# A change to a kernel

A Trainium2 kernel in raw Bass. Each change is traced through the code before it is run; then its result is given, and at the end why.

## The inputs

From the reference program:

~~~python
D_MODEL = 1024
BATCH = 1
SEQ = 2048
DEPTH = 2
GRID_W = 64
CTX_LEN = 256
HEAD_DIM = 64
N_Q_HEADS = 12
N_KV_HEADS = 4
Q_PER_KV = N_Q_HEADS // N_KV_HEADS
ATTN_W = N_Q_HEADS * HEAD_DIM
KV_W = N_KV_HEADS * HEAD_DIM
ROPE_THETA = 10000.0
ROPE_PAIRS = HEAD_DIM // 4
Q_BLOCK = 128
N_FGROUPS = 4
FGROUP_W = 64
FNET_W = N_FGROUPS * FGROUP_W
EVEN_MIX_W = ATTN_W + FNET_W
EVEN_IN_W = 2 * ATTN_W + 2 * KV_W + 2 * FNET_W
EVEN_SPLITS = [ATTN_W, 2 * ATTN_W, 2 * ATTN_W + KV_W, 2 * ATTN_W + 2 * KV_W, 2 * ATTN_W + 2 * KV_W + FNET_W]
MLSTM_HEADS = 4
MLSTM_HEAD_DIM = 256
MLSTM_W = MLSTM_HEADS * MLSTM_HEAD_DIM
CHUNK = 128
N_GATES = 4 * MLSTM_HEADS
ODD_IN_W = 5 * MLSTM_W + N_GATES
ODD_SPLITS = [MLSTM_W, 2 * MLSTM_W, 3 * MLSTM_W, 4 * MLSTM_W, 5 * MLSTM_W]
N_EVEN = (DEPTH + 1) // 2
N_ODD = DEPTH // 2
ALPHA = (2.0 * DEPTH) ** 0.25
BETA = (8.0 * DEPTH) ** -0.25
EPS = 1e-6
kernel_name = 'hybrid_gqa_fnet_mlstm_prefix_dit'
_drawn_inputs = setup_inputs
def setup_inputs(seed: int = 0) -> dict:
    key = jax.random.key(seed)
    ks = jax.random.split(key, 17)
    nrm = lambda k, shape, std: jax.random.normal(k, shape, jnp.float32) * std
    lin = jnp.linspace(3.0, 6.0, MLSTM_HEADS, dtype=jnp.float32)
    zer = jnp.zeros((MLSTM_HEADS,), jnp.float32)
    gate_base = jnp.concatenate([zer, lin, zer, lin])
    return {
        'x': nrm(ks[0], (BATCH, SEQ, D_MODEL), 1.0),
        'c': nrm(ks[1], (BATCH, D_MODEL), 1.0),
        'ctx': nrm(ks[2], (BATCH, CTX_LEN, D_MODEL), 1.0),
        'c_ctx': nrm(ks[3], (D_MODEL,), 1.0),
        'ada_w': nrm(ks[4], (DEPTH, D_MODEL, 3 * D_MODEL), 0.5 * D_MODEL ** -0.5),
        'ada_b': nrm(ks[5], (DEPTH, 3 * D_MODEL), 0.02),
        'post_ln_gain': 1.0 + nrm(ks[6], (DEPTH, D_MODEL), 0.02),
        'post_ln_bias': nrm(ks[7], (DEPTH, D_MODEL), 0.02),
        'even_w_in': nrm(ks[8], (N_EVEN, D_MODEL, EVEN_IN_W), D_MODEL ** -0.5),
        'even_q_gain': 1.0 + nrm(ks[9], (N_EVEN, HEAD_DIM), 0.02),
        'even_k_gain': 1.0 + nrm(ks[10], (N_EVEN, HEAD_DIM), 0.02),
        'even_f_gain': 1.0 + nrm(ks[11], (N_EVEN, N_FGROUPS, FGROUP_W), 0.02),
        'even_w_fmix': nrm(ks[12], (N_EVEN, N_FGROUPS, FGROUP_W, FGROUP_W), FGROUP_W ** -0.5),
        'even_w_out': nrm(ks[13], (N_EVEN, EVEN_MIX_W, D_MODEL), BETA * EVEN_MIX_W ** -0.5),
        'odd_w_in': nrm(ks[14], (N_ODD, D_MODEL, ODD_IN_W), D_MODEL ** -0.5),
        'odd_gate_bias': gate_base + nrm(ks[15], (N_ODD, N_GATES), 0.1),
        'odd_w_out': nrm(ks[16], (N_ODD, MLSTM_W, D_MODEL), BETA * MLSTM_W ** -0.5),
    }
def setup_inputs(seed=0):
    import zlib
    import numpy as np
    out = dict(_drawn_inputs(seed))
    spreads = {}
    factors = {'even_q_gain': 8.0, 'even_k_gain': 8.0, 'even_f_gain': 21.807}
    for name, (base, spread) in spreads.items():
        noise = np.random.default_rng([zlib.crc32(name.encode()), seed]).standard_normal(out[name].shape)
        drawn = base * np.exp(spread * noise) if base else spread * noise
        out[name] = __import__('jax').numpy.asarray(drawn.astype(out[name].dtype))
    for name, factor in factors.items():
        out[name] = (out[name] * factor).astype(out[name].dtype)
    return out
~~~

## The kernel

This version passes the check below. Parts that the changes do not touch are left out, as marked.

~~~python
from contextlib import ExitStack
import numpy as np
import concourse.bass as bass
from concourse import mybir
F32 = mybir.dt.float32
F32R = mybir.dt.float32r
ALU = mybir.AluOpType
ACT = mybir.ActivationFunctionType
AX = mybir.AxisListType
P = 128
D = 1024
KD = D // P
SEQ, CTX = 2048, 256
T = SEQ + CTX
NT = T // P
CT = CTX // P
LT = SEQ // P
GRID_W = 64
HD = 64
NQ, NKV = 12, 4
QPK = NQ // NKV
QW, KVW, FW = NQ * HD, NKV * HD, 256
MH, MD = 4, 256
W0_COLS = 2560
W1_COLS = 5 * D
CH = 512
# ... lines 27 to 33 left out
    def __init__(self, nc):
        self.nc, self.stack, self.all, self.sems = nc, ExitStack(), ExitStack(), []
    def sb(self, name, shape, dt=F32):
        return self.stack.enter_context(self.nc.sbuf_tensor(name, shape, dt))
    def ps(self, name, shape=(P, 512)):
        return self.stack.enter_context(self.nc.psum_tensor(name, list(shape), F32))
    def sem(self, name, count=None):
        new = [self.nc.alloc_semaphore(name if count is None else f"{name}{i}") for i in range(count or 1)]
        self.sems += new
        return new[0] if count is None else new
# ... lines 44 to 55 left out
    def __init__(self, eng, sem, base=0):
        self.eng, self.sem, self.base, self.n = eng, sem, base, 0
    def did(self, ins):
        ins.then_inc(self.sem, 1)
        self.n += 1
    def wait(self):
        self.eng.wait_ge(self.sem, self.base + self.n)
class Modulation:
    def __init__(self, nc, m, tag, a, s, chunks, nbuf, nacc):
        self.nc, self.a, self.s, self.chunks, self.nbuf, self.nacc = nc, a, s, chunks, nbuf, nacc
        self.pieces = [(l, c, h) for l, c in chunks for h in range(2)]
        self.turns = [c < 4 for l, c in chunks]
        self.sil, self.sel = m.sb(tag + "sil", [P, KD, 32]), m.sb(tag + "sel", [P, 34])
        self.wbuf, self.bias = m.sb(tag + "w", [P, nbuf, KD // 2, CH]), m.sb(tag + "bias", [1, 2, CH])
        self.rows, self.grow = m.sb(tag + "rows", [P, CH]), m.sb(tag + "grow", [2, CH])
        self.acc = [m.ps(tag + f"acc{i}") for i in range(nacc)]
        self.pcol, self.prow = m.ps(tag + "pcol"), m.ps(tag + "prow")
        self.ld, self.b_ld, self.const = m.sem(tag + "ld", nbuf), m.sem(tag + "b_ld", 2), m.sem(tag + "const")
        self.mm, self.out, self.col_mm, self.row_mm = (m.sem(tag + x) for x in ("mm", "acc_out", "col_mm", "row_mm"))
        self.row_out, self.stored, self.done = m.sem(tag + "row_out"), m.sem(tag + "stored"), m.sem(tag + "done")
    def load(self, eng, i):
        l, c, h = self.pieces[i]
        if i >= self.nbuf:
            eng.wait_ge(self.mm, i - self.nbuf + 1)
        src = self.a["ada_w"][l, h * 512:(h + 1) * 512, c * CH:(c + 1) * CH]
        eng.dma_start(self.wbuf[:, i % self.nbuf], src.rearrange("(k p) n -> p k n", p=P)).then_inc(self.ld[i % self.nbuf], 16)
        if h == 0:
            n = i // 2
            if n >= 2:
                eng.wait_ge(self.mm, 2 * n - 2)
            eng.dma_start(self.bias[:, n % 2, :], self.a["ada_b"][l:l + 1, c * CH:(c + 1) * CH]).then_inc(self.b_ld[n % 2], 16)
# ... lines 87 to 176 left out
def split_mm(nc, out, s_hi, s_lo, m_hi, m_lo, start, stop):
    nc.tensor.matmul(out, s_hi, m_hi, start=start, stop=False)
    nc.tensor.matmul(out, s_hi, m_lo, start=False, stop=False)
    return nc.tensor.matmul(out, s_lo, m_hi, start=False, stop=stop)
def projections(nc, m, a, s, keep, layer):
    L0 = layer == 0
# ... lines 183 to 191 left out
    K, RING, NST, NACC, PIECES, NX = len(steps), 2, 3, 3, 2, 3
    by_act = [c == 0 or (L0 and c >= GATED) for c, _ in steps]
    KP = KD // PIECES
    mod = keep["mod"]
    hall = m.sb(tag + "hall", [P, KD, NT, P])
    h_hi, h_lo = m.sb(tag + "h_hi", [P, RING, KD, P], F32R), m.sb(tag + "h_lo", [P, RING, KD, P], F32R)
    wst = m.sb(tag + "wst", [P, KP, CH])
    whi, wlo = m.sb(tag + "whi", [P, 2, KD, CH], F32R), m.sb(tag + "wlo", [P, 2, KD, CH], F32R)
    stage = m.sb(tag + "stage", [P, NST, NAR if L0 else CH])
    x = m.sb(tag + "x", [P, NX, D])
    stats, mv, rstd = m.sb(tag + "stats", [P, 2, 2, 6]), m.sb(tag + "mv", [P, 2, 2]), m.sb(tag + "rstd", [P, 2, 1])
    half, eps, warm = m.sb(tag + "half", [P, 1]), m.sb(tag + "eps", [P, 1]), m.sb(tag + "warm", [P, 1])
    tp = [m.ps(tag + f"tp{i}", (P, 2, 512)) for i in range(2)]
# ... lines 205 to 218 stand in the diff
    hi_done, lo_done, mm_done = m.sem(tag + "hi"), m.sem(tag + "lo"), m.sem(tag + "mm")
    out_done, out_act, stored, warm_done = m.sem(tag + "out"), m.sem(tag + "out_act"), m.sem(tag + "stored", NST), m.sem(tag + "warm_d")
    w1_ld, w1_hi, w1_lo = m.sem(tag + "w1_ld"), m.sem(tag + "w1_hi"), m.sem(tag + "w1_lo")
    w1_st = hall[:, 0:KP, NT - 4:, :].rearrange("p k t n -> p k (t n)")
    def evicted(eng, k):
        if by_act[k]:
            eng.wait_ge(out_act, sum(by_act[:k + 1]))
        else:
            eng.wait_ge(out_done, k + 1 - sum(by_act[:k + 1]))
    def staged_out(eng, n):
# ... lines 229 to 236 stand in the diff
        @block.sync
        def _(sp):
            def load_x(n):
# ... lines 240 to 244 left out
            for k, (c, t) in enumerate(steps):
# ... lines 246 to 249 left out
                if not L0 and c == 0:
                    sp.wait_ge(g_out, t + 1)
                    sp.dma_start(s["graw"][:, t * P:(t + 1) * P], gst[:, t % 2, :]).then_inc(g_stored[t % 2], 16)
# ... lines 253 to 261 left out
        def _(act):
            def load_w(j):
                c, i = divmod(j, PIECES)
                src = w_src[i * KP * P:(i + 1) * KP * P, c * CH:(c + 1) * CH].rearrange("(k p) n -> p k n", p=P)
# ... lines 266 to 271 left out
            def split_w(j):
# ... lines 273 to 281 left out
                nc.scalar.activation(whi[:, c % 2, part, :], wst[:], ACT.Copy).then_inc(w_hi, 1)
            def modulate(n):
                staged_out(act, n)
                act.wait_ge(tr_done, n + 1)
                for k in range(KD // 2, KD):
                    ins = nc.scalar.activation(hall[:, k, n, :], tp[n % 2][:, k // 4, (k % 4) * P:(k % 4 + 1) * P],
                                               ACT.Identity, bias=mod[:, layer, 0, n, k:k + 1], scale=mod[:, layer, 1, n, k:k + 1])
                ins.then_inc(hf_act, 1)
            def high(k):
                c, t = steps[k]
                act.wait_ge(hf_dve, t + 1)
# ... lines 293 to 316 stand in the diff
                if k + 1 < K:
                    high(k + 1)
                if c == 0 and t + 2 < NT:
                    modulate(t + 2)
                if by_act[k]:
                    act.wait_ge(mm_done, k + 1)
                    if k >= NST:
                        act.wait_ge(stored[k % NST], 16 * (k // NST))
# ... lines 325 to 330 stand in the diff
                elif c >= GATED:
                    act.wait_ge(mm_done, k + 1)
# ... lines 333 to 341 left out
        def _(pool):
            nc.gpsimd.memset(half[:], -0.5).then_inc(ready, 1)
            nc.gpsimd.memset(eps[:], EPS).then_inc(ready, 1)
            pool.wait_ge(ready, 2)
            def inverse_deviation(n):
                pool.wait_ge(var_done, n + 1)
                nc.gpsimd.tensor_tensor(rstd[:, n % 2, :], mv[:, n % 2, 1:2], eps[:], ALU.add).then_inc(ready, 1)
                pool.wait_ge(ready, n + 3)
                nc.gpsimd.tensor_tensor(rstd[:, n % 2, :], rstd[:, n % 2, :], half[:], ALU.pow).then_inc(rstd_done, 1)
            def low_w(j):
                c, i = divmod(j, PIECES)
                part = slice(i * KP, (i + 1) * KP)
                pool.wait_ge(w_ld, 16 * max(j, 1))
                pool.wait_ge(w_hi, max(j, 1))
                nc.gpsimd.tensor_tensor(wlo[:, c % 2, part, :], wst[:], whi[:, c % 2, part, :].bitcast(F32), ALU.subtract).then_inc(w_lo, 1)
# ... lines 357 to 366 stand in the diff
                    low_w(2)
            for j in range(3, PIECES * NCH):
# ... lines 369 to 439 left out
        def _(pe):
            def turned(n):
# ... lines 442 to 450 left out
            for k, (c, t) in enumerate(steps):
# ... lines 452 to 457 left out
                for i in range(KD):
                    if k == first_of[c] and i % KP == 0:
                        piece_low(pe, PIECES * c + i // KP)
                    mm = split_mm(nc, acc[k % NACC][:], h_hi[:, r, i, :], h_lo[:, r, i, :], whi[:, c % 2, i, :], wlo[:, c % 2, i, :], i == 0, i == KD - 1)
# ... lines 462 to 472 stand in the diff
    if not (isinstance(n, int) and n <= 0):
        eng.wait_ge(sem, base + n)
def over_turns(eng, count, before, body, after=None):
# ... lines 476 to 485 left out
def tile(fn, count, n, p, v, step):
    q = (p + step) % 2
    w = v + (p + step - q) // 2
# ... lines 489 to 495 stand in the diff
    rope = m.sb("hd_rope", [P, NR_RAW, 2, 32])
    table = m.sb("hd_table", [P, 2, 2, 4, 32])
    sq = m.sb("hd_sq", [P, NS, HD])
    ss, rs = m.sb("hd_ss", [P, 2, NS]), m.sb("hd_rs", [P, 2, NS])
    eps, half = m.sb("hd_eps", [P, NS]), m.sb("hd_half", [P, NS])
# ... lines 501 to 503 left out
    un = m.sb("hd_un", [P, 2, FW])
    g4, gf = m.sb("hd_g4", [P, 4, 32]), m.sb("hd_gf", [P, FW])
    qhi, qlo = m.sb("hd_qhi", [P, 2, 2, NPAIR // 2, P], F32R), m.sb("hd_qlo", [P, 2, 2, NPAIR // 2, P], F32R)
    rows = m.sb("hd_rows", [P, T // 2], F32R)
    tq = [m.ps(f"hd_tq{i}", (P, 2, 512)) for i in range(2)]
    tk = m.ps("hd_tk")
    gain_ld, fgain_ld, ld, v_ld = m.sem("hd_gain_ld"), m.sem("hd_fgain_ld"), m.sem("hd_ld", NR_RAW), m.sem("hd_v_ld")
    fixed_done, g_done, gf_done, table_done = (m.sem("hd_" + x) for x in ("fixed", "g", "gf", "table_done"))
# ... lines 512 to 515 left out
    stored, un_stored = m.sem("hd_stored", 2), m.sem("hd_un_stored", 2)
    mod = Modulation(nc, m, "hm_", a, s, [(0, 4), (0, 5)] + [(1, c) for c in range(6)], 2, 1)
    PIECES = len(mod.pieces)
    three = lambda t: t[:, :, 0:NPAIR // 2 * P].rearrange("p b (i n) -> p b i n", n=P)
    four = lambda t: t[:].rearrange("p (h n) -> p h n", n=P)
    with nc.Block() as block:
        @block.sync
        def _(sp):
            def load(n):
                sp.dma_start(raw[:, n % NR_RAW, :], s["proj0"][n * P:(n + 1) * P, 0:C_GATE]).then_inc(ld[n % NR_RAW], 16)
                sp.dma_start(rope[:, n % NR_RAW], a["rope"][n * P:(n + 1) * P]).then_inc(ld[n % NR_RAW], 16)
            def store(n):
# ... lines 528 to 530 left out
                for e in range(2):
                    for w, part in enumerate((qhi, qlo)):
                        sp.dma_start(pairs[e, w, :, :, n * P:(n + 1) * P],
                                     part[e * HD:(e + 1) * HD, n % 2].rearrange("p b i n -> p (b i) n").bitcast(F32)).then_inc(stored[n % 2], 16)
# ... lines 535 to 540 stand in the diff
            for n in range(NT):
                if n + 1 < PIECES:
                    mod.load(sp, n + 1)
                if n:
                    store(n - 1)
                if n + NR_RAW < NT:
                    sp.wait_ge(sq_done, n + 1)
                    sp.wait_ge(px_done, 2 * n + 2)
                    sp.wait_ge(un_done, NU * (n + 1))
# ... lines 550 to 724 left out
def attention(nc, m, a, s, keep, kres, vres, tag, q0, nq, nb, nk):
    W = nq * P
    NP, NB = nk // 2, QPK * nb
    LAT = NP > 1
    TOTAL = NKV * NB
    RING, QB = 6, 2 if LAT else TOTAL
# ... lines 731 to 733 left out
    NS = len(spans)
    NX = nq * NS
# ... lines 736 to 760 left out
    stored = m.sem(tag + "stored", 2)
# ... lines 762 to 767 left out
        V = NB // 2
# ... lines 769 to 781 left out
    with nc.Block() as block:
# ... lines 783 to 789 left out
            def load(n, p):
                h = n // nb
                cols = bass.ds((q0 + (n % nb) * nq) * P, W)
                sp.dma_start(qa[:, p, :].bitcast(F32), s["q"][bass.ds(h, 1), :, cols].rearrange("h p n -> p (h n)")).then_inc(q_ld[p], 16)
                sp.dma_start(qb[0:HD, p, :].bitcast(F32), s["q"][bass.ds(h, 1), 0:HD, cols].rearrange("h p n -> p (h n)")).then_inc(q_ld[p], 16)
# ... lines 795 to 895 left out
            def add(n, p, i):
                dve.wait_ge(e_done, n * NP + IN_DVE[i + 1] + 1)
                if i == 0:
                    if not (fixed(n) and n == 0):
                        dve.wait_ge(comb_done, n)
                    V.tensor_tensor(acc_d[:], e[:, pair(p, 0)], e[:, pair(p, 1)], ALU.add).then_inc(add_d, 1)
                else:
                    dve.wait_ge(add_d, n * 2 + i)
                    V.tensor_tensor(acc_d[:], acc_d[:], e[:, pair(p, IN_DVE[i + 1])], ALU.add).then_inc(add_d, 1)
# ... lines 905 to 945 left out
        def _(pe):
# ... lines 947 to 1025 left out
            if LAT:
                for j in range(NP - C, NP):
                    values(NKV - 1, n, 1, j)
                folded(n, 1)
            else:
                values(NKV - 1, n, n, 0)
# ... lines 1032 to 1167 stand in the diff
    tag = f"mo{layer}_"
    t0 = 0 if L0 else CT
    N = NT - t0
    whi, wlo = out_weights.whi, out_weights.wlo
    x_src = a["x"] if L0 else s["x1"]
# ... lines 1173 to 1182 left out
    stats, mv, rstd, half = m.sb(tag + "stats", [P, 2, 6]), m.sb(tag + "mv", [P, 2]), m.sb(tag + "rstd", [P, 1]), m.sb(tag + "half", [P, 1])
# ... lines 1184 to 1187 left out
    mm_done, chain, var_done, rstd_done = m.sem(tag + "mm"), m.sem(tag + "chain"), m.sem(tag + "var"), m.sem(tag + "rstd_d")
    nrm_done, fin_done, stored, ready, h_sum = m.sem(tag + "nrm"), m.sem(tag + "fin"), m.sem(tag + "stored", 2), m.sem(tag + "ready"), m.sem(tag + "hsum")
    acc_out = m.sem(tag + "acc_out")
    first = lambda n: isinstance(n, int) and n == 0
    with nc.Block() as block:
# ... lines 1193 to 1223 left out
            def high_part(n, p, v):
                act.wait_ge(tr_done, n + 1)
                if not (isinstance(n, int) and n < 2):
                    act.wait_ge(mm_done, n - 1)
                nc.scalar.activation(y_hi[:, p], tp[p][:].rearrange("p a (k n) -> p (a k) n", n=P), ACT.Copy).then_inc(hi_done, 1)
# ... lines 1229 to 1263 left out
        def _(dve):
            K = 3
# ... lines 1266 to 1313 left out
        def _(pe):
            def products(n, p):
# ... lines 1316 to 1318 left out
                for h in range(2):
                    for k in range(KD):
                        mm = split_mm(nc, acc[p][:, h, :], y_hi[:, p, k, :], y_lo[:, p, k, :], whi[:, k, h * CH:(h + 1) * CH], wlo[:, k, h * CH:(h + 1) * CH], k == 0, k == KD - 1)
                mm.then_inc(mm_done, 1)
            def turned(n, p, v):
# ... lines 1324 to 1332 left out
            over_turns(pe, N, lambda: turned(0, 0, 0), body)
    m.end()
def gate_rows(nc, m, a, s, keep, cols, dec):
# ... lines 1336 to 1341 stand in the diff
    tp = [m.ps(f"gr_tp{i}") for i in range(2)]
    ld, ready, v_done, soft = m.sem("gr_ld"), m.sem("gr_ready"), m.sem("gr_v"), m.sem("gr_soft", 2)
    sums_done, small_ld, small_done, cols_ld = m.sem("gr_sums"), m.sem("gr_small_ld"), m.sem("gr_small"), m.sem("gr_cols_ld")
# ... lines 1345 to 1347 left out
    DIR = (slice(0, MH), slice(32, 32 + MH))
    FW_, BW_ = slice(0, 32), slice(32, R)
    end = (slice(P - 1, P), slice(0, 1))
    with nc.Block() as block:
# ... lines 1352 to 1359 stand in the diff
                sp.dma_start(tot[DIR[d], :], cum[d][:, end[d]]).then_inc(small_ld, 16)
                sp.dma_start(amax[DIR[d], :], cmax[d][:, end[d]]).then_inc(small_ld, 16)
# ... lines 1362 to 1366 left out
            for d in range(2):
                sp.dma_start(s["dec"][d * MH:(d + 1) * MH, :], decr[DIR[d], :]).then_inc(dec_stored, 16)
            sp.wait_ge(dec_stored, 32)
            sp.dma_start(dec[:], s["dec"].rearrange("r c -> (r c)").unsqueeze(0).broadcast_to([P, 2 * MH * NT])).then_inc(dec_ld, 16)
            for d in range(2):
                sp.wait_ge(big_done, d + 1)
                sp.dma_start(s["mrow"][d * MH:(d + 1) * MH, :].rearrange("h (c n) -> (h c) n", n=P), big[d][:]).then_inc(m_stored, 16)
            sp.wait_ge(m_stored, 32)
            sp.wait_ge(dec_ld, 16)
        @block.gpsimd
# ... lines 1377 to 1386 stand in the diff
                nc.scalar.activation(tmp[d][:], tmp[d][:], ACT.Exp, scale=-1.0).then_inc(soft[d], 1)
            for d in range(2):
# ... lines 1389 to 1393 left out
            for d in range(2):
                for t, sc in ((wgt[d], 1.0), (itr[d], 1.0), (low[d], -1.0)):
                    n += 1
                    act.wait_ge(arg_done, n)
                    nc.scalar.activation(t[:], t[:], ACT.Exp, scale=sc).then_inc(exp_done, 1)
        @block.vector
        def _(dve):
            c = Steps(dve, v_done)
            V = nc.vector
# ... lines 1403 to 1416 stand in the diff
                V.tensor_copy(itr[d][:, 0:1], cum[d][:, end[d]]).then_inc(sums_done, 1)
            dve.wait_ge(small_ld, 64)
            dve.wait_ge(ready, 9)
            for dst, src in ((tot_t, tot), (amax_t, amax)):
# ... lines 1421 to 1430 left out
            V.tensor_tensor(decr[:], m_in[:], m_last[:], ALU.subtract).then_inc(small_done, 1)
# ... lines 1432 to 1439 left out
            for d in range(2):
                dve.wait_ge(tr_done, d + 1)
                src = tp[d][:, 0:NQT * HC].rearrange("p (q r) -> p q r", q=NQT)
# ... lines 1443 to 1453 left out
def mlstm(nc, m, a, s, keep, cols, dec, out_weights):
    VC, RING, NVW = MD + 2, 3, 3
# ... lines 1456 to 1472 left out
    ld = [[m.sem(f"ml_ld{d}{p}") for p in range(2)] for d in range(2)]
# ... lines 1474 to 1477 left out
    stored = [m.sem(f"ml_stored{i}") for i in range(RING)]
# ... lines 1479 to 1482 left out
    NC, NU = len(ctx_units), len(units)
    fresh = [v < TURNS // 2 for v, *_ in units]
    before = [sum(fresh[:u]) for u in range(NU + 1)]
# ... lines 1486 to 1494 left out
            def load(d, p, c, latent):
                rows = slice(c * P, (c + 1) * P)
                sp.dma_start(kb[:, d, p, :], s["proj1"][rows, C1_K:C1_K + D]).then_inc(ld[d][p], 16)
                if latent:
                    sp.dma_start(qb[:, d, p, :], s["proj1"][rows, C1_Q:C1_Q + D]).then_inc(ld[d][p], 16)
                    sp.dma_start(bound[:, d, p], s["mrow"][d * MH:(d + 1) * MH, rows].unsqueeze(0).broadcast_to([P, MH, P])).then_inc(ld[d][p], 16)
                sp.dma_start(vb[:, d, p, :, 0:MD], s["proj1"][rows, C1_V:C1_V + D].rearrange("p (h n) -> p h n", n=MD)).then_inc(ld[d][p], 16)
# ... lines 1502 to 1690 left out
def laid_out(x, c, ctx, c_ctx, ada_w, ada_b, post_ln_gain, post_ln_bias, even_w_in, even_q_gain, even_k_gain,
# ... lines 1692 to 1703 left out
    mix = np.zeros((2, P, P), even_w_fmix.dtype)
    for g in range(4):
        o = (g % 2) * HD
        mix[g // 2, o:o + HD, o:o + HD] = even_w_fmix[0, g]
    a["fmix"] = mix
    a["w_out0"], a["w_out1"] = even_w_out[0], odd_w_out[0]
# ... lines 1710 to 1718 stand in the diff
    return {n: np.ascontiguousarray(np.asarray(v)) for n, v in a.items()}
def tables():
    t = {"ident": np.eye(P)}
    t["mod_sel"] = np.concatenate([np.tile(np.eye(32)[:, 0:2], (4, 1)), np.eye(P)[:, 0:1] * (np.arange(32) < 2)], 1)
# ... lines 1723 to 1731 left out
    for name, length in (("dft_lat", SEQ), ("dft_ctx", CTX)):
        R = length // P
        p, r, mm = np.arange(P)[:, None, None], np.arange(R)[None, :, None], np.arange(P)[None, None, :]
# ... lines 1735 to 1742 left out
def program(nc, a, out):
# ... lines 1744 to 1769 left out
    attention(nc, m, a, s, keep, kres, vres, "ac_", 0, CT, 1, CT)
    m.end()
# ... lines 1772 to 1785 stand in the diff
    gate_rows(nc, m, a, s, keep, cols, dec)
    m.end()
    mlstm(nc, m, a, s, keep, cols, dec, out_weights)
# ... lines 1789 to 1804 left out
~~~

## The check

Each version is built for the chip and then run in the instruction-level simulator with its race detector on. The run must end, and the outputs must be finite and agree with the reference within bounds. A version can fail by a data race, a semaphore race, a deadlock, NaN or inf, wrong values, a read of memory that it has not written, or a refusal by the build. The simulator fills memory that was never written with NaN and refuses most reads of bytes that still belong to an earlier tile. The race detector takes semaphore waits and drains, with what follows from them, as order. Queue order serves between TensorE's matmuls and transposes, except in the row-tile case below; on another engine it does not order a compute instruction's write after an earlier compute instruction's read, whatever the distance. It also counts as data races, when nothing orders them, two engines on one PSUM bank and 32-partition quadrant, reads included; two matmuls from different row tiles of one tiling mode into one bank and quadrant; and two Pool instructions in which different Q7 cores both read or both write the same 16 partitions, the cores being counted from each operand's start partition. A wait on an engine's compute instruction covers its earlier compute instructions. Most reads of SBUF or PSUM bytes last written under another tensor's name are refused, padding included.

## Change 1, to the kernel above

~~~diff
--- before.py
+++ after.py
@@ -205,14 +205,12 @@
     acc = [m.ps(tag + f"acc{i}") for i in range(NACC)]
     if not L0:
         sg = m.sb(tag + "sg", [P, CH])
-        wg_hi, wg_lo = m.sb(tag + "wg_hi", [P, KD, P], F32R), m.sb(tag + "wg_lo", [P, KD, P], F32R)
+        wg = m.sb(tag + "wg", [P, KD, 32])
         gst, gbias = m.sb(tag + "gst", [P, 2, P]), m.sb(tag + "gbias", [P, 1])
         gacc = m.ps(tag + "gacc")
-        g_ld, g_hi, g_lo = m.sem(tag + "g_ld"), m.sem(tag + "g_hi"), m.sem(tag + "g_lo")
+        g_ld = m.sem(tag + "g_ld")
         g_mm, g_out, g_stored = m.sem(tag + "g_mm"), m.sem(tag + "g_out"), m.sem(tag + "g_stored", 2)
         sg_done, sgz_done = m.sem(tag + "sg_done"), m.sem(tag + "sgz_done")
-        wg_st = hall[:, KP:KP + 2, NT - 4:, :]
-        by_tile = lambda w: w[:].rearrange("p (a b) n -> p a b n", a=2)
     x_ld, stats_done, var_done, rstd_done, xn_done = m.sem(tag + "x_ld", NX), m.sem(tag + "stats_d"), m.sem(tag + "var"), m.sem(tag + "rstd_d"), m.sem(tag + "xn")
     ready, tr_done, hf_dve, hf_act = m.sem(tag + "ready"), m.sem(tag + "tr"), m.sem(tag + "hf_dve"), m.sem(tag + "hf_act")
     w_ld, w_hi, w_lo = m.sem(tag + "w_ld"), m.sem(tag + "w_hi"), m.sem(tag + "w_lo")
@@ -229,8 +227,6 @@
         if n == NT - 4:
             eng.wait_ge(w1_lo, 1)
             eng.wait_ge(w1_hi, 1)
-            if not L0:
-                eng.wait_ge(g_lo, 1)
     def piece_low(eng, j):
         eng.wait_ge(w1_lo, 1) if j == 1 else eng.wait_ge(w_lo, j if j else 1)
     with nc.Block() as block:
@@ -293,24 +289,18 @@
                 act.wait_ge(hf_act, t + 1)
                 if k >= RING:
                     act.wait_ge(mm_done, k - RING + 1)
-                    if not L0 and k - RING < NT:
-                        act.wait_ge(g_mm, k - RING + 1)
                 nc.scalar.activation(h_hi[:, k % RING], hall[:, :, t, :], ACT.Copy).then_inc(hi_done, 1)
             act.wait_ge(ready, 2)
             nc.scalar.activation(warm[:], half[:], ACT.Identity).then_inc(warm_done, 1)
             load_w(0)
             load_w(1)
             if not L0:
-                for i in range(2):
-                    act.dma_start(wg_st[:, i], a["w_gate"][i * KP * P:(i + 1) * KP * P].rearrange("(k p) n -> p k n", p=P)).then_inc(g_ld, 16)
+                act.dma_start(wg[:], a["w_gate"].rearrange("(k p) n -> p k n", p=P)).then_inc(g_ld, 16)
                 act.dma_start(gbias[:], a["gate_bias"]).then_inc(g_ld, 16)
             split_w(0)
             modulate(0)
             high(0)
             split_w(1)
-            if not L0:
-                act.wait_ge(g_ld, 48)
-                nc.scalar.activation(by_tile(wg_hi), wg_st, ACT.Copy).then_inc(g_hi, 1)
             modulate(1)
             for k, (c, t) in enumerate(steps):
                 i = k - first_of[c]
@@ -325,6 +315,7 @@
                     nc.scalar.activation(stage[:, k % NST, :], acc[k % NACC][:], ACT.Silu if c else ACT.Copy).then_inc(out_act, 1)
                     if not L0:
                         act.wait_ge(g_mm, t + 1)
+                        act.wait_ge(g_ld, 32)
                         if t >= 2:
                             act.wait_ge(g_stored[t % 2], 16 * (t // 2))
                         nc.scalar.activation(gst[:, t % 2, :], gacc[:, 0:P], ACT.Identity, bias=gbias[:]).then_inc(g_out, 1)
@@ -357,10 +348,6 @@
             inverse_deviation(0)
             inverse_deviation(1)
             low_w(0)
-            if not L0:
-                pool.wait_ge(g_ld, 48)
-                pool.wait_ge(g_hi, 1)
-                nc.gpsimd.tensor_tensor(by_tile(wg_lo), wg_st, by_tile(wg_hi).bitcast(F32), ALU.subtract).then_inc(g_lo, 1)
             for n in range(2, NT):
                 inverse_deviation(n)
                 if n == 8:
@@ -462,11 +449,15 @@
                 mm.then_inc(mm_done, 1)
                 if not L0 and c == 0:
                     if t == 0:
-                        pe.wait_ge(g_lo, 1)
+                        pe.wait_ge(g_ld, 32)
                     else:
                         pe.wait_ge(g_out, t)
-                    for i in range(KD):
-                        mm = split_mm(nc, gacc[:, 0:P], wg_hi[:, i, :], wg_lo[:, i, :], h_hi[:, r, i, :], h_lo[:, r, i, :], i == 0, i == KD - 1)
+                    pe.wait_ge(hf_dve, t + 1)
+                    pe.wait_ge(hf_act, t + 1)
+                    for half in range(2):
+                        for g in range(4):
+                            i = 4 * half + g
+                            mm = nc.tensor.matmul(gacc[32 * g:32 * g + 32, 0:P], wg[:, i, :], hall[:, i, t, :], start=(half == 0), stop=(half == 1))
                     mm.then_inc(g_mm, 1)
     m.end()
 def wait(eng, sem, base, n):
@@ -489,7 +480,7 @@
     if not isinstance(n, int) or 0 <= n + step < count:
         fn(n + step, q, w)
 def heads(nc, m, a, s, keep, kres, vres):
-    NHD, NU, NR_RAW = NQ + NKV, FW // HD, 3
+    NHD, NU, NR_RAW = NQ + NKV, FW // HD, 4
     NS, ND, NPAIR = NHD + NU, NQ + 2 * NKV, NQ // 2
     SPLIT = ((0, NQ), (NQ, NHD))
     raw = m.sb("hd_raw", [P, NR_RAW, C_GATE])
@@ -535,6 +526,7 @@
             load(0)
             load(1)
             load(2)
+            load(3)
             sp.dma_start(mod.sel[:], a["mod_sel"]).then_inc(mod.const, 16)
             sp.dma_start(mod.sil[:], s["sil"]).then_inc(mod.const, 16)
             mod.load(sp, 0)
@@ -1032,136 +1024,213 @@
                 folded(n - 1, n - 1)
                 folded(n, n)
 class OutWeights:
-    def __init__(self, nc, m, layer, w):
+    def __init__(self, nc, m, layer, w, depth):
         tag = f"ow{layer}_"
-        self.nc, self.w, self.tag = nc, w, tag
+        self.nc, self.w, self.tag, self.depth = nc, w, tag, depth
         self.whi, self.wlo = m.sb(tag + "whi", [P, KD, D], F32R), m.sb(tag + "wlo", [P, KD, D], F32R)
-        self.wst = m.sb(tag + "wst", [P, D])
+        self.wst = m.sb(tag + "wst", [P, depth, D])
     def signals(self, m):
-        self.ld, self.hi, self.lo = (m.sem(self.tag + x) for x in ("ld", "hi", "lo"))
+        self.ld, self.hi, self.lo = m.sem(self.tag + "ld", self.depth), m.sem(self.tag + "hi"), m.sem(self.tag + "lo")
     def load(self, eng, k):
-        eng.wait_ge(self.lo, k)
-        eng.dma_start(self.wst[:], self.w[bass.ds(k * P, P), :]).then_inc(self.ld, 16)
+        if k >= self.depth:
+            eng.wait_ge(self.lo, k - self.depth + 1)
+        eng.dma_start(self.wst[:, k % self.depth], self.w[k * P:(k + 1) * P, :]).then_inc(self.ld[k % self.depth], 16)
     def high_part(self, act, k):
-        act.wait_ge(self.ld, k * 16 + 16)
-        self.nc.scalar.activation(self.whi[:, k, :], self.wst[:], ACT.Copy).then_inc(self.hi, 1)
+        act.wait_ge(self.ld[k % self.depth], k // self.depth * 16 + 16)
+        self.nc.scalar.activation(self.whi[:, k, :], self.wst[:, k % self.depth], ACT.Copy).then_inc(self.hi, 1)
     def low_part(self, pool, k):
         pool.wait_ge(self.hi, k + 1)
-        self.nc.gpsimd.tensor_tensor(self.wlo[:, k, :], self.wst[:], self.whi[:, k, :].bitcast(F32), ALU.subtract).then_inc(self.lo, 1)
+        self.nc.gpsimd.tensor_tensor(self.wlo[:, k, :], self.wst[:, k % self.depth], self.whi[:, k, :].bitcast(F32), ALU.subtract).then_inc(self.lo, 1)
 def fourier(nc, m, a, s, keep, out_weights):
     jobs = ((0, CT, "dft_ctx"), (CT, LT, "dft_lat"))
-    H = LT // 2
+    H, Q = LT // 2, LT // 4
     u = m.sb("fo_u", [P, NT, FW])
     ev, od = m.sb("fo_ev", [P, H - 1, FW]), m.sb("fo_od", [P, H - 1, FW])
+    ep, em, op, om = (m.sb("fo_" + x, [P, Q - 1, FW]) for x in ("ep", "em", "op", "om"))
+    side = m.sb("fo_side", [P, 14, FW])
     z = m.sb("fo_z", [P, H + 1 + 2, 3, FW])
     tabs = [m.sb("fo_" + name, [P, 2, R, P]) for _, R, name in jobs]
     head_tab, mix = m.sb("fo_head", [P, 2, P]), m.sb("fo_mix", [P, 2, P])
-    g12 = m.sb("fo_g", [P, 2, 2, P])
-    yt = m.sb("fo_yt", [P, 2, 4, P])
-    o = m.sb("fo_o", [P, 2, FW])
+    g = m.sb("fo_g", [P, 3, 2, P])
+    yt, back = m.sb("fo_yt", [P, 2, 4, P]), m.sb("fo_back", [P, 2, 4, P])
+    NO = 6
+    o = m.sb("fo_o", [P, NO, FW])
     pg, py, po = m.ps("fo_pg"), [m.ps(f"fo_py{i}") for i in range(2)], [m.ps(f"fo_po{i}") for i in range(2)]
-    ld, chain, z_done = m.sem("fo_ld"), m.sem("fo_chain"), m.sem("fo_z_done")
+    small_ld, u_ld, tab_ld = m.sem("fo_small_ld"), m.sem("fo_u_ld"), m.sem("fo_tab_ld")
+    chain, ctx_done, even_done, odd_done = (m.sem("fo_" + x) for x in ("chain", "ctx", "even", "odd"))
     g_mm, g_done = m.sem("fo_g_mm"), m.sem("fo_g_done")
-    y_mm, y_out, o_mm, o_out, stored = m.sem("fo_y_mm"), m.sem("fo_y_out"), m.sem("fo_o_mm"), m.sem("fo_o_out"), m.sem("fo_stored", 2)
+    y_mm, y_out, back_out, o_mm, o_out, stored = m.sem("fo_y_mm"), m.sem("fo_y_out"), m.sem("fo_back_out"), m.sem("fo_o_mm"), m.sem("fo_o_out"), m.sem("fo_stored", NO)
     out_weights.signals(m)
-    outs = [(j, R, r, (H + 1 + r if j == 0 else min(r, R - r)), j == 1 and r > H) for j, (_, R, _) in enumerate(jobs) for r in range(R)]
+    sums = [(0, 0, H + 1), (0, 1, H + 2)] + [(1, r, r) for r in (0, 8, 4, 2, 6, 1, 3, 5, 7)]
+    turned = [j == 1 and 0 < r < H for j, r, _ in sums]
+    outs = [(y, False) for y in range(2)] + [(y, flip) for y in range(2, len(sums)) for flip in ((False, True) if turned[y] else (False,))]
+    first_out = [next(n for n, (v, _) in enumerate(outs) if v == y) for y in range(len(sums))]
+    ends = [max(n for n, (v, _) in enumerate(outs) if v == y) for y in range(len(sums))]
+    assert len(outs) == NT
     with nc.Block() as block:
         @block.sync
         def _(sp):
-            sp.dma_start(head_tab[:], a["dft_head"].rearrange("c p n -> p c n")).then_inc(ld, 16)
-            sp.dma_start(mix[:], a["fmix"].rearrange("c p n -> p c n")).then_inc(ld, 16)
-            sp.dma_start(u[:], s["un"].rearrange("(t p) n -> p t n", p=P)).then_inc(ld, 16)
-            for tab, (_, _, name) in zip(tabs, jobs):
-                sp.dma_start(tab[:], a[name]).then_inc(ld, 16)
-            for k in range(KD):
+            sp.dma_start(u[:, CT:CT + H], s["un"][CTX:CTX + H * P].rearrange("(t p) n -> p t n", p=P)).then_inc(u_ld, 16)
+            sp.dma_start(head_tab[:], a["dft_head"].rearrange("c p n -> p c n")).then_inc(small_ld, 16)
+            sp.dma_start(mix[:], a["fmix"].rearrange("c p n -> p c n")).then_inc(small_ld, 16)
+            sp.dma_start(tabs[0][:], a["dft_ctx"]).then_inc(small_ld, 16)
+            sp.wait_ge(u_ld, 48)
+            sp.dma_start(tabs[1][:], a["dft_lat"]).then_inc(tab_ld, 16)
+            for k in range(2):
                 out_weights.load(sp, k)
-            for n, (j, R, r, _, _) in enumerate(outs):
+            for n, (y, flip) in enumerate(outs):
+                j, r, _ = sums[y]
+                R = jobs[j][1]
                 sp.wait_ge(o_out, n + 1)
                 rows = s["four"][0:CTX] if j == 0 else s["four"][CTX:T]
-                sp.dma_start(rows.rearrange("(m r) c -> r m c", r=R)[r], o[:, n % 2, :]).then_inc(stored[n % 2], 16)
-            for i in range(2):
-                sp.wait_ge(stored[i], 16 * (len(outs) // 2))
+                sp.dma_start(rows.rearrange("(m r) c -> r m c", r=R)[R - r if flip else r], o[:, n % NO, :]).then_inc(stored[n % NO], 16)
+                if n % 2 and 2 + n // 2 < KD:
+                    out_weights.load(sp, 2 + n // 2)
+            for i in range(NO):
+                sp.wait_ge(stored[i], 16 * (len(outs) // NO))
         @block.gpsimd
         def _(pool):
             for k in range(KD):
                 out_weights.low_part(pool, k)
         @block.vector
         def _(dve):
-            dve.wait_ge(ld, 80)
+            V = nc.vector
             c = Steps(dve, chain)
-            c.did(nc.vector.tensor_tensor(z[:, H + 1, 0, :], u[:, 0], u[:, 1], ALU.add))
-            c.did(nc.vector.tensor_tensor(z[:, H + 2, 0, :], u[:, 0], u[:, 1], ALU.subtract))
+            C1, C2, C3 = (float(np.cos(np.pi * i / 8)) for i in (1, 2, 3))
+            def add(out, x, y, op=ALU.add):
+                c.did(V.tensor_tensor(out, x, y, op))
+            def fused(out, x, k, y, op=ALU.add):
+                c.did(V.scalar_tensor_tensor(out, x, float(k), y, ALU.mult, op))
+            re, im = (lambda r: z[:, r, 0, :]), (lambda r: z[:, r, 1, :])
+            s0, d0, bp, bm, t, t2, bb, gp, gm, h1, h3, w, b, d = (side[:, i] for i in range(14))
+            dve.wait_ge(u_ld, 48)
+            add(re(H + 1), u[:, 0], u[:, 1])
+            V.tensor_tensor(re(H + 2), u[:, 0], u[:, 1], ALU.subtract).then_inc(ctx_done, 1)
             x = u[:, CT:]
-            c.did(nc.vector.tensor_tensor(ev[:], x[:, 1:H], x[:, LT - 1:H:-1], ALU.add))
-            c.did(nc.vector.tensor_tensor(od[:], x[:, 1:H], x[:, LT - 1:H:-1], ALU.subtract))
-            for r in range(H + 1):
-                c.did(nc.vector.tensor_tensor(z[:, r, 0, :], x[:, 0], x[:, H], ALU.add if r % 2 == 0 else ALU.subtract))
-            c.did(nc.vector.memset(z[:, 0:H + 1:H, 1:3, :], 0.0))
-            for i in range(1, H):
-                c.wait()
-                for r in range(H + 1):
-                    co = float(np.cos(2 * np.pi * ((i * r) % LT) / LT))
-                    c.did(nc.vector.scalar_tensor_tensor(z[:, r, 0, :], ev[:, i - 1], co, z[:, r, 0, :], ALU.mult, ALU.add))
-                for r in range(1, H):
-                    si = -float(np.sin(2 * np.pi * ((i * r) % LT) / LT))
-                    if i == 1:
-                        c.did(nc.vector.tensor_scalar(z[:, r, 1, :], od[:, 0], si, None, ALU.mult))
-                    else:
-                        c.did(nc.vector.scalar_tensor_tensor(z[:, r, 1, :], od[:, i - 1], si, z[:, r, 1, :], ALU.mult, ALU.add))
+            add(ev[:], x[:, 1:H], x[:, LT - 1:H:-1])
+            add(s0, x[:, 0], x[:, H])
+            add(d0, x[:, 0], x[:, H], ALU.subtract)
+            add(od[:], x[:, 1:H], x[:, LT - 1:H:-1], ALU.subtract)
             c.wait()
-            nc.vector.tensor_scalar(z[:, 1:H, 2, :], z[:, 1:H, 1, :], -1.0, None, ALU.mult).then_inc(z_done, 1)
+            add(ep[:], ev[:, 0:Q - 1], ev[:, H - 2:Q - 1:-1])
+            add(em[:], ev[:, 0:Q - 1], ev[:, H - 2:Q - 1:-1], ALU.subtract)
+            add(bp, s0, ev[:, Q - 1])
+            add(bm, s0, ev[:, Q - 1], ALU.subtract)
+            add(op[:], od[:, 0:Q - 1], od[:, H - 2:Q - 1:-1])
+            add(om[:], od[:, 0:Q - 1], od[:, H - 2:Q - 1:-1], ALU.subtract)
+            c.wait()
+            add(t2, ep[:, 0], ep[:, 2])
+            add(bb, bp, ep[:, 1])
+            add(t, ep[:, 0], ep[:, 2], ALU.subtract)
+            add(re(4), bp, ep[:, 1], ALU.subtract)
+            fused(gp, em[:, 1], C2, d0)
+            fused(gm, em[:, 1], -C2, d0)
+            c.did(V.tensor_scalar(h1, em[:, 2], C3, None, ALU.mult))
+            c.did(V.tensor_scalar(h3, em[:, 2], -C1, None, ALU.mult))
+            add(w, om[:, 0], om[:, 2])
+            add(im(4), om[:, 2], om[:, 0], ALU.subtract)
+            fused(b, op[:, 1], C2, od[:, Q - 1])
+            fused(d, op[:, 1], C2, od[:, Q - 1], ALU.subtract)
+            c.wait()
+            add(re(0), bb, t2)
+            add(re(8), bb, t2, ALU.subtract)
+            fused(re(2), t, C2, bm)
+            fused(re(6), t, -C2, bm)
+            fused(h1, em[:, 0], C1, h1)
+            fused(h3, em[:, 0], C3, h3)
+            fused(im(2), w, -C2, om[:, 1], ALU.subtract)
+            fused(im(6), w, -C2, om[:, 1])
+            c.did(V.tensor_scalar(s0, op[:, 2], C1, None, ALU.mult))
+            c.did(V.tensor_scalar(d0, op[:, 2], -C3, None, ALU.mult))
+            c.wait()
+            V.tensor_scalar(z[:, 2:H:2, 2, :], z[:, 2:H:2, 1, :], -1.0, None, ALU.mult).then_inc(even_done, 1)
+            add(re(1), gp, h1)
+            add(re(7), gp, h1, ALU.subtract)
+            add(re(3), gm, h3)
+            add(re(5), gm, h3, ALU.subtract)
+            fused(bp, op[:, 0], C3, s0)
+            fused(bm, op[:, 0], C1, d0)
+            c.wait()
+            fused(im(1), bp, -1.0, b, ALU.subtract)
+            add(im(7), b, bp, ALU.subtract)
+            fused(im(3), bm, -1.0, d, ALU.subtract)
+            add(im(5), d, bm, ALU.subtract)
+            c.wait()
+            V.tensor_scalar(z[:, 1:H:2, 2, :], z[:, 1:H:2, 1, :], -1.0, None, ALU.mult).then_inc(odd_done, 1)
             for n in range(len(outs)):
                 dve.wait_ge(o_mm, n + 1)
-                if n >= 2:
-                    dve.wait_ge(stored[n % 2], 16 * (n // 2))
-                nc.vector.tensor_copy(o[:, n % 2, :], po[n % 2][:, 0:FW]).then_inc(o_out, 1)
+                if n >= NO:
+                    dve.wait_ge(stored[n % NO], 16 * (n // NO))
+                V.tensor_copy(o[:, n % NO, :], po[n % 2][:, 0:FW]).then_inc(o_out, 1)
         @block.scalar
         def _(act):
-            for k in range(KD):
+            act.dma_start(u[:, 0:CT], s["un"][0:CTX].rearrange("(t p) n -> p t n", p=P)).then_inc(u_ld, 16)
+            act.dma_start(u[:, CT + H:], s["un"][CTX + H * P:].rearrange("(t p) n -> p t n", p=P)).then_inc(u_ld, 16)
+            act.wait_ge(g_mm, 1)
+            src = pg[:].rearrange("p (c h n) -> p c h n", c=2, h=2)
+            nc.scalar.activation(g[:, 0:2], src, ACT.Copy).then_inc(g_done, 1)
+            nc.scalar.activation(g[:, 2], src[:, 1], ACT.Copy, scale=-1.0).then_inc(g_done, 1)
+            k = 0
+            for y in range(len(sums)):
+                act.wait_ge(y_mm, y + 1)
+                if y >= 2:
+                    act.wait_ge(o_mm, ends[y - 2] + 1)
+                src = py[y % 2][:].rearrange("p (c n) -> p c n", c=4)
+                nc.scalar.activation(yt[:, y % 2], src, ACT.Copy).then_inc(y_out, 1)
+                if turned[y]:
+                    nc.scalar.activation(back[:, y % 2], src[:, :, ::-1], ACT.Copy).then_inc(back_out, 1)
+                if y >= 4 and k < KD:
+                    out_weights.high_part(act, k)
+                    k += 1
+            while k < KD:
                 out_weights.high_part(act, k)
-            act.wait_ge(g_mm, 1)
-            nc.scalar.activation(g12[:], pg[:].rearrange("p (c h n) -> p c h n", c=2, h=2), ACT.Copy).then_inc(g_done, 1)
-            for n in range(len(outs)):
-                act.wait_ge(y_mm, n + 1)
-                if n >= 2:
-                    act.wait_ge(o_mm, n - 1)
-                nc.scalar.activation(yt[:, n % 2], py[n % 2][:].rearrange("p (c n) -> p c n", c=4), ACT.Copy).then_inc(y_out, 1)
+                k += 1
         @block.tensor
         def _(pe):
-            pe.wait_ge(ld, 80)
+            pe.wait_ge(small_ld, 48)
             for c in range(2):
                 for h in range(2):
                     mm = nc.tensor.matmul(pg[:, (2 * c + h) * P:(2 * c + h + 1) * P], head_tab[:, c, :], mix[:, h, :], start=True, stop=True)
             mm.then_inc(g_mm, 1)
-            pe.wait_ge(z_done, 1)
+            pe.wait_ge(ctx_done, 1)
             def mixed(n):
-                pe.wait_ge(y_out, n + 1)
+                y, flip = outs[n]
+                if flip:
+                    pe.wait_ge(back_out, sum(turned[:y + 1]))
+                else:
+                    pe.wait_ge(y_out, y + 1)
                 if n == 0:
-                    pe.wait_ge(g_done, 1)
+                    pe.wait_ge(g_done, 2)
                 if n >= 2:
                     pe.wait_ge(o_out, n - 1)
+                src = back if flip else yt
                 for h in range(2):
                     for c in range(2):
-                        mm = nc.tensor.matmul(po[n % 2][:, h * P:(h + 1) * P], yt[:, n % 2, 2 * h + c, :], g12[:, c, h, :], start=(c == 0), stop=(c == 1))
+                        mm = nc.tensor.matmul(po[n % 2][:, h * P:(h + 1) * P], src[:, y % 2, 2 * h + c, :], g[:, 2 if flip and c else c, h, :], start=(c == 0), stop=(c == 1))
                 mm.then_inc(o_mm, 1)
-            for n, (j, R, r, slot, conj) in enumerate(outs):
-                if n >= 2:
-                    pe.wait_ge(y_out, n - 1)
+            for y, (j, r, slot) in enumerate(sums):
+                if y == 2:
+                    pe.wait_ge(tab_ld, 16)
+                    pe.wait_ge(even_done, 1)
+                if y == 7:
+                    pe.wait_ge(odd_done, 1)
+                if y >= 2:
+                    pe.wait_ge(y_out, y - 1)
+                    pe.wait_ge(back_out, sum(turned[:y - 1]))
                 co, si = tabs[j][:, 0, r, :], tabs[j][:, 1, r, :]
                 re, im, nim = (z[:, slot, i, :] for i in range(3))
-                if conj:
-                    im, nim = nim, im
                 for h in range(2):
                     cols = slice(h * P, (h + 1) * P)
                     for c, terms in enumerate((((re, co), (im, si)), ((re, si), (nim, co)))):
-                        if j == 0:
+                        if j == 0 or r in (0, H):
                             terms = terms[:1]
-                        dst = py[n % 2][:, (2 * h + c) * P:(2 * h + c + 1) * P]
+                        dst = py[y % 2][:, (2 * h + c) * P:(2 * h + c + 1) * P]
                         for i, (lhs, rhs) in enumerate(terms):
                             mm = nc.tensor.matmul(dst, lhs[:, cols], rhs, start=(i == 0), stop=(i == len(terms) - 1))
                 mm.then_inc(y_mm, 1)
-                if n:
-                    mixed(n - 1)
+                if y:
+                    for n in range(first_out[y - 1], ends[y - 1] + 1):
+                        mixed(n)
             mixed(len(outs) - 1)
 def mixer_out(nc, m, a, s, keep, layer, out, out_weights):
     L0 = layer == 0
@@ -1336,6 +1405,8 @@
     HC, R, NQT = MH * NT, 36, 4
     grid = lambda n, w=P: [m.sb(f"gr_{n}{d}", [HC, w]) for d in range(2)]
     li, lf, tmp, cum, av, cmax, big, wgt, itr, low = (grid(n) for n in ("li", "lf", "tmp", "cum", "av", "cmax", "big", "wgt", "itr", "low"))
+    parts = [m.sb(f"gr_parts{d}", [HC, 2, 4, P]) for d in range(2)]
+    f_sum, i_sum = m.sem("gr_f_sum", 2), m.sem("gr_i_sum", 2)
     m_in_c, m_last_c = grid("m_in_c", 1), grid("m_last_c", 1)
     small = lambda n: m.sb("gr_" + n, [R, NT])
     tot, amax, tot_t, amax_t, m_t, m_in_t, m_in, m_last, decr = (small(n) for n in ("tot", "amax", "tot_t", "amax_t", "m_t", "m_in_t", "m_in", "m_last", "decr"))
@@ -1352,8 +1423,9 @@
         @block.sync
         def _(sp):
             for d in range(2):
-                for dst, row in ((lf[d], 64 + 32 * d), (li[d], 32 * d)):
-                    sp.dma_start(dst[:], s["graw"][row:row + MH, :].rearrange("h (c n) -> (h c) n", n=P)).then_inc(ld, 16)
+                for kind, row in enumerate((8 + 4 * d, 4 * d)):
+                    for g in range(4):
+                        sp.dma_start(parts[d][:, kind, g, :], s["graw"][32 * g + row:32 * g + row + MH, :].rearrange("h (c n) -> (h c) n", n=P)).then_inc(ld, 16)
             sp.wait_ge(ready, 9)
             for d in range(2):
                 sp.wait_ge(sums_done, d + 1)
@@ -1377,10 +1449,15 @@
         def _(pool):
             for t in (tot, amax, tot_t, amax_t, m_t, m_in_t, m_in, m_last, decr):
                 nc.gpsimd.memset(t[:], 0.0).then_inc(ready, 1)
+            pool.wait_ge(ld, 256)
+            for d in range(2):
+                nc.gpsimd.tensor_tensor(parts[d][:, 1, 0:2, :], parts[d][:, 1, 0:2, :], parts[d][:, 1, 2:4, :], ALU.add).then_inc(i_sum[d], 1)
+                pool.wait_ge(i_sum[d], 1)
+                nc.gpsimd.tensor_tensor(li[d][:], parts[d][:, 1, 0, :], parts[d][:, 1, 1, :], ALU.add).then_inc(i_sum[d], 1)
         @block.scalar
         def _(act):
-            act.wait_ge(ld, 64)
             for d in range(2):
+                act.wait_ge(f_sum[d], 2)
                 nc.scalar.activation(tmp[d][:], lf[d][:], ACT.Abs).then_inc(soft[d], 1)
             for d in range(2):
                 act.wait_ge(soft[d], 1)
@@ -1403,14 +1480,20 @@
             def do(ins):
                 c.did(ins)
                 c.wait()
-            dve.wait_ge(ld, 64)
+            dve.wait_ge(ld, 256)
             for d in range(2):
+                V.tensor_tensor(parts[d][:, 0, 0:2, :], parts[d][:, 0, 0:2, :], parts[d][:, 0, 2:4, :], ALU.add).then_inc(f_sum[d], 1)
+                dve.wait_ge(f_sum[d], 1)
+                V.tensor_tensor(lf[d][:], parts[d][:, 0, 0, :], parts[d][:, 0, 1, :], ALU.add).then_inc(f_sum[d], 1)
+            for d in range(2):
+                dve.wait_ge(f_sum[d], 2)
                 step = 1 if d == 0 else -1
                 do(V.tensor_scalar(big[d][:], lf[d][:], 0.0, None, ALU.min))
                 dve.wait_ge(soft[d], 3)
                 do(V.tensor_tensor(big[d][:], big[d][:], tmp[d][:], ALU.subtract))
                 do(V.memset(low[d][:], 1.0))
                 do(V.tensor_tensor_scan(cum[d][:, ::step], low[d][:, ::step], big[d][:, ::step], 0.0, ALU.mult, ALU.add))
+                dve.wait_ge(i_sum[d], 2)
                 do(V.tensor_tensor(av[d][:], li[d][:], cum[d][:], ALU.subtract))
                 do(V.memset(wgt[d][:], 0.0))
                 do(V.tensor_tensor_scan(cmax[d][:, ::step], wgt[d][:, ::step], av[d][:, ::step], -MASKED, ALU.add, ALU.max))
@@ -1710,9 +1793,9 @@
     w = odd_w_in[0]
     oz = w[:, 3 * D:5 * D].reshape(D, 2, 4, CH // 2).transpose(0, 2, 1, 3).reshape(D, 2 * D)
     a["w1"] = np.concatenate([w[:, D:3 * D], w[:, 0:D], oz], 1)
-    wg = np.zeros((D, P), w.dtype)
+    wg = np.zeros((D, 32), w.dtype)
     gb = np.zeros((P, 1), odd_gate_bias.dtype)
-    for kind, row in ((0, 0), (1, 64), (2, 32), (3, 96)):
+    for kind, row in ((0, 0), (1, 8), (2, 4), (3, 12)):
         wg[:, row:row + MH] = w[:, 5 * D + kind * MH:5 * D + (kind + 1) * MH]
         gb[row:row + MH, 0] = odd_gate_bias[0, kind * MH:(kind + 1) * MH]
     a["w_gate"], a["gate_bias"] = wg, gb
@@ -1772,14 +1855,14 @@
     attention(nc, m, a, s, keep, kres, vres, "al_", CT, 4, LT // 4, NT)
     m.end()
     attention_stack.close()
-    out_weights = OutWeights(nc, m, 0, a["w_out0"])
+    out_weights = OutWeights(nc, m, 0, a["w_out0"], 2)
     weights_stack, m.stack = m.stack, ExitStack()
     fourier(nc, m, a, s, keep, out_weights)
     m.end()
     mixer_out(nc, m, a, s, keep, 0, s["x1"], out_weights)
     weights_stack.close()
     projections(nc, m, a, s, keep, 1)
-    out_weights = OutWeights(nc, m, 1, a["w_out1"])
+    out_weights = OutWeights(nc, m, 1, a["w_out1"], 1)
     weights_stack, m.stack = m.stack, ExitStack()
     cols, dec = m.sb("cols", [P, 2, 4, MH, NT]), m.sb("dec", [P, 2 * MH * NT])
     scan_stack, m.stack = m.stack, ExitStack()
~~~

### Trace

**Step 1. The diff in order.**
- projections setup: `wg_hi`/`wg_lo` become `wg` [P, 8, 32]. `g_hi`, `g_lo`, `wg_st` and `by_tile` go.
- `staged_out` and `high`: the waits on `g_lo` and `g_mm` go.
- ACT and Pool: one `wg` DMA, `g_ld` totals 32, and the split of the gate weights goes.
- PE gates: fp32 matmuls from `hall` into four 32-partition groups of `gacc`.
- heads: `NR_RAW` 3 to 4, plus `load(3)`.
- `OutWeights`: staging ring `depth`, with `ld` now a list.
- `fourier`: factored 16-point sums, 11 `sums` giving 18 `outs`, mirrored `back`, `o` ring of 6, new semaphores.
- gate_rows: `parts`, `f_sum`, `i_sum`, `ld` to 256. laid_out: gate columns repacked. program: depths 2 and 1.

**Step 2. Gate matmuls.** Does `start` in one group clear another's bits? The outputs `gacc[32 * g:32 * g + 32, 0:P]` lie in four different quadrants. The Trainium skill's PSUM page makes the zero region bank × quadrant on trn2, so `half == 0` clears only its own group and `half == 1` adds to it. All 128 rows are used, so different row tiles do not arise. ACT reads `gacc` after `g_mm >= t + 1`, and PE rewrites it after `g_out >= t`.

The new reader of `hall[:, i, t, :]` waits on `hf_dve` and `hf_act` at t + 1, the counts `high` uses. `wg` and `gbias` give 16 + 16 = 32, which matches both waits. `h_hi` has no gate reader left, so dropping `g_mm` from `high` leaves `mm_done` as its release. The left-out DVE lines cannot be checked for the removed names.

**Step 3. Gate rows.** Do rows match? Kinds 0, 1, 2, 3 go to rows 0, 8, 4, 12. Forget is read at 8 + 4d (8, 12) and input at 4d (0, 4), which agrees. The bias sits only in rows 0 to 15, hence in one of four partials.

The loads number 2 × 2 × 4 = 16, giving 256. `f_sum[d]` reaches 1 before the second add reads, and 2 before ACT reads `lf`. `i_sum[d] >= 2` precedes the read of `li`. All Pool operands here start at partition 0, so core k keeps its own rows.

**Step 4. heads.** Tiles 0 to 3 are loaded first. Trip n = 0 waits for tile 0's readers before the load of tile 4 reuses slot 0. The last refill is n = 13, for tile 17. The consumer waits are left out.

**Step 5. OutWeights.** At depth 2, load 2 waits `lo >= 1` and writes slot 0 again. `high_part(2)` waits `ld[0] >= 32`, and load 0 plus load 2 give 32. Pool's `hi` wait carries the load, so `lo` frees both readers. Depth 1 gives the old counts. The calls in mlstm are left out.

**Step 6. fourier space.** In bytes:
- u 18432; ev and od 14336; the four folded tensors 12288; side 14336; z 33792.
- Tables 2048 + 16384; head and mix 2048; g 3072; yt and back 8192; o 6144.

The sum is 131072. The output weights add 65536 + 8192, for 204800. Against about 212,800 that leaves about 8,000 for what `keep` holds. `mod`, if it is [P, 2, 2, 18, 8], takes 2304, and an identity takes 512, for 207616 and about 5,200 spare. The true total of `keep` is not printed. PSUM uses five banks.

**Step 7. The folded sums.** With `ev` = x_i + x_(16−i):
- r = 0, 8 use `bb` ± `t2`. r = 4 is `bp − ep2`. r = 2, 6 are `bm ± C2·(ep1 − ep3)`.
- r = 1, 7 are `gp ± h1`, and r = 3, 5 are `gm ± h3`, with cosines (C1, C2, C3) and (C3, −C2, −C1).
- Imaginary r = 1 is −(C3·op1 + C2·op2 + C1·op3 + od4), which is `−bp − b`. r = 7 is `b − bp`. r = 3 and r = 5 agree likewise. r = 2 is −C2·w − om2, r = 4 is om3 − om1, and r = 6 is −C2·w + om2.

Does reuse of `s0`, `d0`, `bp`, `bm` race? The last readers of `s0` are in the second group, of `d0` and `bp` in the third, and of `bm` in the fourth. A `c.wait()` follows each group before the overwrite. Slots 0 and 8 never read `im`, because `terms[:1]` is taken.

**Step 8. Output lists.** `sums` has 11 entries, and `turned` is true for y = 4 to 10 (r = 4, 2, 6, 1, 3, 5, 7). `outs`: y = 0 to 3 give n = 0 to 3. Then y = 4 gives 4, 5; y = 5 gives 6, 7; y = 6 gives 8, 9; y = 7 gives 10, 11; y = 8 gives 12, 13; y = 9 gives 14, 15; y = 10 gives 16, 17. That is 18, so the assert holds.

**Step 9. Does PE issue all 18 mixes?** The loop runs `for n in range(first_out[y - 1], ends[y - 1] + 1): mixed(n)`.
- y = 1: n = 0. y = 5: n = 4, 5. y = 10: `first_out[9]` = 14 and `ends[9]` = 15, so n = 14, 15.
- After the loop comes the unchanged `mixed(len(outs) - 1)`, which is `mixed(17)` alone.

`mixed(16)` is never issued. In the old code each sum had one output, so a single tail call was enough; the last sum now has two.

Following the values: the loop leaves `o_mm` = 16. `mixed(17)` waits `back_out >= 7`, which ACT gives after y = 10, and `o_out >= 16`, which DVE gives after n = 15. It writes `po[1]` and raises `o_mm` to 17. DVE n = 16 waits `o_mm >= 17`, passes and copies old `po[0]`. DVE n = 17 waits `o_mm >= 18`, and no instruction remains to increment it. SP then stays at `o_out >= 18`. Nothing orders this differently on another schedule.

**Step 10. Is anything met before it?** SP's load 2 at n = 1 waits `lo >= 1`, which needs ACT at y = 4 with `o_mm >= 3`; the six `o` slots let DVE go on. Load 7 at n = 11 waits `lo >= 6`, supplied by ACT at y = 9 with `o_mm >= 12`. DVE n = 11 needs only store 5. No earlier cycle appears. For `yt` and `back`, `o_mm >= ends[y - 2] + 1` covers both mixes. `py` is released by `y_out >= y - 1` and `back_out >= sum(turned[:y - 1])`.

The stale copy at n = 16 touches `po[0]` while PE writes only `po[1]`, so no conflict arises; its wrong values would matter only if the run ended.

**Step 11. Weighing.** The missing `mixed(16)` is certain on every schedule: `o_mm` stops at 17 against a wait for 18. The unprinted `keep` total leaves a small chance of a build refusal. The forecast is a hang in `fourier`, with Vector and Sync waiting for ever.

Verdict before the run: it deadlocks (chance of passing: 2 in 100).

### Result

The version deadlocked.

~~~text
DeadlockException: Deadlock detected!
simulate(): machine quiescent with 5 timeline(s) still parked — deadlock:
  The program has branches, so an instruction said to be still to come may never run.
  Core 0: DVE is stuck at I-15976 (EventSemaphore, just before kernel.py:1164): fo_o_mm (Sem112) is 17 and must be >= 18. Everything found on this core that adds to it has run; PE I-16240 (Matmult, kernel.py:1209) is the last in program order.
  Core 0: PE is stuck at I-16249 (EventSemaphore, just after kernel.py:1209): barrier_Pool_Activation_PE_DVE_SP_release (Sem97) is 0 and must be >= 1. PL I-16256 (EventSemaphore) would add 4, but comes 1 instruction after I-16255, where PL is stuck; 17 more instructions would add to it.
  Core 0: PL is stuck at I-16255 (EventSemaphore, just after kernel.py:1043): barrier_Pool_Activation_PE_DVE_SP_gather (Sem96) is 2 and must be >= 4. SP I-16252 (Drain) would add 1, but comes 5 instructions after I-15850, where SP is stuck; 69 more instructions would add to it.
  Core 0: ACT is stuck at I-16247 (EventSemaphore, just after kernel.py:1040): barrier_Pool_Activation_PE_DVE_SP_release (Sem97) is 0 and must be >= 1. PL I-16256 (EventSemaphore) would add 4, but comes 1 instruction after I-16255, where PL is stuck; 17 more instructions would add to it.
  Core 0: SP is stuck at I-15850 (DMACopy, kernel.py:1086): fo_o_out (Sem113) is 17 and must be >= 18. DVE I-15977 (TensorCopy, kernel.py:1164) would add 1, but comes 1 instruction after I-15976, where DVE is stuck.
~~~

## Trying a fix

Step 9 found this fault. The message matches it: `fo_o_mm` is 17 where DVE must see 18, and `fo_o_out` is 17 where SP must see 18. The tail `mixed(len(outs) - 1)` issues one of the last sum's two mixes. A repair must issue outputs 16 and 17 in order.

~~~diff
--- before.py
+++ after.py
@@ -1232,5 +1232,6 @@
                     for n in range(first_out[y - 1], ends[y - 1] + 1):
                         mixed(n)
-            mixed(len(outs) - 1)
+            for n in range(first_out[-1], len(outs)):
+                mixed(n)
 def mixer_out(nc, m, a, s, keep, layer, out, out_weights):
     L0 = layer == 0
~~~

The tail now runs n = 16 and 17, so `o_mm` and `o_out` reach 18 and all three stores of each `o` slot finish. `mixed(16)` waits `y_out >= 11` and `o_out >= 15`, both supplied. The space total held at the build. The risk left is what the hang hid: values of the folded sums, the packed gate rows, and races in later phases whose lines are partly left out. Chance of passing: 77 in 100.

The patched version passed the check.

The run confirms that both last outputs are issued and that the remaining changed code passes the simulator; the patched version was not run on a chip. The patch cures the fault: output 16 is really computed. It gives up no overlap and no part of the change, and the printed code shows no other place to mend.

## Why change 1 failed

The rule comes from the code: a wait for a count can pass only if that many increments are issued, so the outputs issued in the loop and in the tail together must equal the consumer's rounds. Before the change each sum had one output, so a tail of one call completed the list.

A chip would hang too (not run): the Trainium skill's page on debugging hangs lists unsatisfiable semaphore waits as a cause.

The trace in hindsight. The forecast was right, and for the real cause. Step 9 decided it, with the list from step 8; both hold.

Step 6 guessed the contents of `keep`; the run built, and the patched version adds no buffer, so the doubt whether the build would accept the space is settled. Steps 2, 4 and 5 left the unprinted lines of projections, heads and mlstm open; the pass of the patched version closes them for the simulator only. The stale copy of step 10 is absent from the patched version.

To carry over. When a software-pipelined loop starts to issue a variable number of results per round, recount the tail after the loop as well: list the indices issued in the loop and the tail, and compare their number with the consumer's waits.
